# A change to a kernel

A Trainium2 kernel in raw Bass. Each change is traced through the code before it is run; then its result is given, and at the end why.

## The inputs

From the reference program:

~~~python
D_MODEL = 1024
BATCH = 1
SEQ = 512
DEPTH = 2
GRID_W = 64
CTX_LEN = 256
HEAD_DIM = 64
GQA_Q_HEADS = 8
GQA_KV_HEADS = 2
GQA_GROUP = GQA_Q_HEADS // GQA_KV_HEADS
DIFF_HEADS = 4
DIFF_V_DIM = 2 * HEAD_DIM
CONV_CH = 512
CONV_WIDTH = 31
D_FF = -(-8 * D_MODEL // (3 * 256)) * 256
Q_BLOCK = 128
ROPE_THETA = 10000.0
EPS = 1e-6
ATTN_SCALE = HEAD_DIM ** -0.5
GQA_Q_W = GQA_Q_HEADS * HEAD_DIM
GQA_KV_W = GQA_KV_HEADS * HEAD_DIM
DIFF_QK_W = DIFF_HEADS * 2 * HEAD_DIM
DIFF_V_W = DIFF_HEADS * DIFF_V_DIM
CONV_IN_W = 2 * CONV_CH
IN_WIDTHS = (GQA_Q_W, GQA_KV_W, GQA_KV_W, DIFF_QK_W, DIFF_QK_W, DIFF_V_W, CONV_IN_W)
D_IN = sum(IN_WIDTHS)
IN_OFFSETS = tuple(int(v) for v in np.cumsum(IN_WIDTHS)[:-1])
N_BRANCH = 3
kernel_name = "hybrid_gqa_diffattn_conformer_prefix_dit"
~~~

The reference program's inputs, by name, type and shape:

~~~text
x: float32 [1, 512, 1024]
c: float32 [1, 1024]
ctx: float32 [1, 256, 1024]
c_ctx: float32 [1024]
w_mod: float32 [2, 1024, 6144]
b_mod: float32 [2, 6144]
g_norm1: float32 [2, 1024]
w_in: float32 [2, 1024, 3328]
w_gate: float32 [2, 1024, 3072]
b_gate: float32 [2, 3072]
g_q_gqa: float32 [2, 64]
g_k_gqa: float32 [2, 64]
g_q_diff: float32 [2, 64]
g_k_diff: float32 [2, 64]
lambda_q1: float32 [2, 64]
lambda_k1: float32 [2, 64]
lambda_q2: float32 [2, 64]
lambda_k2: float32 [2, 64]
g_subln: float32 [2, 128]
w_dw: float32 [2, 31, 512]
b_dw: float32 [2, 512]
g_conv_ln: float32 [2, 512]
b_conv_ln: float32 [2, 512]
w_a: float32 [2, 512, 1024]
w_b: float32 [2, 512, 1024]
w_c: float32 [2, 512, 1024]
w_out: float32 [2, 1024, 1024]
g_norm2: float32 [2, 1024]
w_ffn_in: float32 [2, 1024, 5632]
w_ffn_out: float32 [2, 2816, 1024]
~~~

## The kernel

This version passes the check below. Parts that the changes do not touch are left out, as marked.

~~~python
from contextlib import ExitStack, contextmanager
import math
import numpy as np
import concourse.bass as bass
from concourse import mybir
F32 = mybir.dt.float32
F32R = mybir.dt.float32r
ALU = mybir.AluOpType
ACT = mybir.ActivationFunctionType
AX_X = mybir.AxisListType.X
P = 128
D = 1024
# ... lines 13 to 15 left out
TOK = LAT + CTX
HEAD = 64
# ... lines 18 to 46 left out
MOD_GROUP = 256
# ... lines 48 to 65 left out
        self.n, self.loops, self.banks = {}, [], banks
    def at(self, name, off=0):
        v = self.n.get(name, 0) + off
        for i, per in self.loops:
            if per.get(name):
                v = i * per[name] + v
        return v
    def pair(self, name, off=0):
        return self.banks[name][self.n.get(name, 0) + off]
    def step(self, name, k=1):
        self.n[name] = self.n.get(name, 0) + k
# ... lines 77 to 110 left out
        for g, (_, n) in enumerate(GROUPS):
# ... lines 112 to 119 left out
def build(nc, xT, vecs, consts, wdw, w_mod, w_in, w_gate, w_br, w_out, w_fi, w_fo, out):
    x_next = nc.dram_tensor("x_next", (P, KC, LAT), F32).ap()
    with ExitStack() as ctx:
# ... lines 123 to 125 left out
        def S(name):
            if name not in sems:
                sems[name] = ctx.enter_context(nc.semaphore("s_" + name))
            return sems[name]
# ... lines 130 to 132 left out
        RB = sb("RB", [P, 2 * KC * TOK], F32R)
        WHI = sb("WHI", [P, SLOTS, KC * P], F32R)
        WLO = sb("WLO", [P, SLOTS, KC * P], F32R)
        STG = sb("STG", [P, STAGES, KC * P], F32)
        X = sb("X", [P, KC, TOK], F32)
# ... lines 138 to 140 left out
        T = sb("T", [P, TOK], F32)
# ... lines 142 to 147 left out
        SCX = sb("SCX", [P, 4 * KC + P - 4], F32R)
# ... lines 149 to 154 left out
        RLN = sb("RLN", [P, 2], F32)
        v4 = lambda t, o, a, b: t[:, o:o + a * b].rearrange("p (a b) -> p a b", b=b)
        cat = lambda t, k, n=TOK: v4(t, k * n, 1, n)[:, 0, :]
        QB = RB[:, 0:4 * TOK].rearrange("p (b s t) -> p b s t", b=2, s=2)
# ... lines 159 to 164 stand in the diff
        PAIR = RB[:, :].rearrange("p (i s t) -> p i s t", i=KC, s=2)
        HOME = [0, 3, 5, 1, 2, 4, 6, 7]
        MOD1 = MOD[:, :, :, :, :].rearrange("p l a k s -> p (l a k s)")
        MM = M[:, 0:KC * TOK].rearrange("p (k t) -> p k t", k=KC)
# ... lines 169 to 174 stand in the diff
        first = [g for i in range(MOD_FIRST // 2) for g in (i, i + MOD_FIRST // 2)]
        LAMS = U[:, 0:VECS - V_LAM]
        SCX4 = SCX[:, 0:4 * KC].rearrange("p (k s) -> p k s", s=4)
        SC = v4(G, 0, KC, 2)
# ... lines 179 to 182 left out
        acc = [ps("acc0", 512), ps("acc1", 512)]
        aux = [ps("aux0", 512), ps("aux1", 512)]
# ... lines 185 to 203 left out
        late = lambda j: j < 3
        pt = lambda j, g: PTS[g % 2 if late(j) else 0]
        def attention_items(l):
            return [(j, i, q, k0) for j in range(HEADS) for i, (q, k0, _) in enumerate(qtiles(l))]
# ... lines 208 to 272 left out
        banks = {"acc": [], "aux": []}
        at = {}
# ... lines 275 to 278 left out
        def _(sp):
            c = Counts(banks)
            def tile(src, n):
                t = c.at("tile")
                s = t % STAGES
                for h, (a, w) in enumerate(halves(n)):
# ... lines 285 to 288 left out
                    sp.dma_start(STG[:, s, a:a + w], src[:, a:a + w]).then_inc(S(f"w_load{s}_{h}"), 16)
# ... lines 290 to 297 left out
            sp.dma_start(X[:, :, :], xT).then_inc(S("x"), 16)
# ... lines 299 to 301 left out
            for l in range(DEPTH):
                for t in [0, 2, 1, 3, *range(4, 10)]:
                    tile(w_in[l, t], KC * P)
                    if l and t == 3:
                        sp.wait_ge(S("x_done"), l)
                        sp.dma_start(x_next, X[:, :, 0:LAT]).then_inc(S("saved"), 16)
# ... lines 308 to 313 left out
                for kind, b, j in merge_order(l):
# ... lines 315 to 321 left out
                    if kind == "branch" and (b, j) == (2, KC - 1):
                        sp.wait_ge(S("madd"), madds(l, 2, AHEAD[l][-1]))
                        sp.wait_ge(S("c_split"), CC * (l + 1))
                        if l == 0:
                            sp.dma_start(X[:, :, :], xT).then_inc(S("x"), 16)
                        else:
                            sp.wait_ge(S("saved"), 16)
                            sp.dma_start(X[:, :, 0:LAT], x_next).then_inc(S("x"), 16)
# ... lines 330 to 344 left out
            for j in range(KC):
                sp.wait_ge(S("x_out"), j + 1)
                sp.dma_start(out[:, j, :], X[:, j, 0:LAT]).then_inc(S("stored"), 16)
            sp.wait_ge(S("stored"), 16 * KC)
        @block.gpsimd
        def _(pool):
# ... lines 351 to 387 left out
        def _(pe):
# ... lines 389 to 392 left out
            def open_acc():
                b = 1 - (in_use[-1] if in_use else banks["acc"][-1][0] if banks["acc"] else 1)
                in_use.append(b)
                n = opened["acc"][b]
                opened["acc"][b] = n + 1
                pe.wait_ge(S(f"acc_free{b}"), n + 1)
                return acc[b]
            def close_acc(mm, b):
                mm.then_inc(S("acc_full"), 1)
                in_use.remove(b)
                banks["acc"].append((b, opened["acc"][b] - 1))
                c.step("acc")
            def open_aux(more=0):
# ... lines 406 to 408 left out
                pe.wait_ge(S(f"aux_free{b}"), n + 1)
                return aux[b]
            def close_aux(mm):
                mm.then_inc(S("aux_full"), 1)
# ... lines 413 to 415 left out
            def wait_free(kind, *uses):
                for u in uses:
                    b, n = banks[kind][u]
                    pe.wait_ge(S(f"{kind}_free{b}"), n + 2)
# ... lines 420 to 425 left out
            def tile(kn, moving, rngs, ready=None, between=None, name=None, where=None, gate=False):
                s = c.at("tile") % SLOTS
                where = where or (len(rngs) - 1, kn // 2)
                for n, (a, w) in enumerate(rngs):
                    dst = open_aux() if gate else open_acc()
                    for k in range(kn):
# ... lines 432 to 437 left out
                        mm = product(dst[:, 0:w], WHI[:, s, k * P:(k + 1) * P], WLO[:, s, k * P:(k + 1) * P],
# ... lines 439 to 446 left out
            def tile_pair(rngs, others, ready, name, other, sem="h_ready"):
# ... lines 448 to 450 left out
                for k in range(KC):
# ... lines 452 to 455 left out
                    for i, (dst, (a, w)) in enumerate([*zip(dsts, rngs), *zip(odsts, others)]):
                        s = (t + (i >= len(rngs))) % SLOTS
                        mm = product(dst[:, 0:w], WHI[:, s, k * P:(k + 1) * P], WLO[:, s, k * P:(k + 1) * P],
# ... lines 459 to 491 left out
            def tile_chunks(name, rngs):
                s = c.at("tile") % SLOTS
                for n, (a, w) in enumerate(rngs):
                    dst = open_acc()
                    for k in range(KC):
                        if n == 0 and k in (0, KC // 2):
                            wait_half(k // (KC // 2))
                        mm = product(dst[:, 0:w], WHI[:, s, k * P:(k + 1) * P], WLO[:, s, k * P:(k + 1) * P],
# ... lines 500 to 507 left out
            def mod_half(q):
# ... lines 509 to 513 left out
                for k in range(4):
                    if k % 2 == 0:
                        wait_half(k // 2)
                    for w in (WHI, WLO):
                        mm = nc.tensor.matmul(sco[0][:, row:row + MOD_GROUP], SCX[:, 4 * (4 * q + k):4 * (4 * q + k) + P],
                                              w[:, s, k * MOD_GROUP:(k + 1) * MOD_GROUP],
                                              start=(q == k == 0 and w is WHI), stop=(q == 1 and k == 3 and w is WLO))
                mm.then_inc(S("mod_full"), 1)
# ... lines 522 to 547 left out
            def scores(l, g, j, q, k0):
# ... lines 549 to 552 left out
                for a, w, o in ([(0, LAT, 0), (LAT, CTX, LAT)] if k0 == 0 else [(LAT, CTX, 0)]):
                    for n, (x, y) in enumerate(((0, 0), (0, 1), (1, 0))):
                        for m in range(2):
                            h = slice(m * HEAD, m * HEAD + HEAD)
                            mm = nc.tensor.matmul(sco[m][:, o:o + w], QB[h, j % 2, x, q:q + P], KB[h, kv, y, a:a + w],
                                                  start=n == 0, stop=n == 2)
                            if n == 2 and (k0 or a):
                                mm.then_inc(S(f"scored{m}"), 1)
                c.step("sc")
            def turn_probs(name, slot, k0):
                c.step("pn")
                pe.wait_ge(S("pn"), c.at("pn"))
                ks = list(range(k0, 6))
                for i, part in enumerate([ks[0:3], ks[3:6]] if k0 == 0 else [ks]):
# ... lines 567 to 571 left out
            def weigh(name, j, g, k0, turned):
                kv = kv_buffer(j)
                wait_free("aux", *turned)
                dst = open_acc()
                for k in range(k0, 6):
                    mm = product(dst[:, 0:256], VB[:, kv, 0, k, :], VB[:, kv, 1, k, :],
# ... lines 578 to 583 stand in the diff
                close_aux(nc.tensor.matmul(open_aux()[:, 0:256], ONES, OSQ, start=True, stop=True))
            def attention(l):
                items = attention_items(l)
                n = n_tok(l)
                parts = lambda k0: 2 if k0 == 0 else 1
# ... lines 589 to 591 left out
                def slot(j, s):
                    for _ in range(FILL[l, kind_of(j + 1)][s]):
# ... lines 594 to 598 left out
                    if s == ends["q"] + 1:
                        head_sums(0, n, (l, j + 1, "qs"), uses("q"))
                    if j + 1 >= 4 and s == ends["k"] + 1:
                        head_sums(1, TOK, (l, j + 1, "ks"), uses("k"))
                    if j + 1 >= 4 and s == ends["v"] + 1:
                        turn_v((l, j + 1, "vt"), uses("v"))
                scores(l, 0, *items[0][0:1], *items[0][2:4])
                for g, (j, i, q, k0) in enumerate(items):
                    if i == 0:
                        chunks = project(j + 1)
                    after = items[g + 1] if g + 1 < len(items) else None
# ... lines 610 to 613 left out
                    if j < 4:
                        turn_probs((l, g, 1), 2 * (g % 2) + 1, k0)
                    if g and items[g - 1][0] >= 4 and items[g - 1][1] % 2:
                        sub_sums((l, g - 1, "ss"), at[l, g - 1, "o"])
                    if i == 0:
# ... lines 619 to 629 stand in the diff
                    slot(j, 2 * i + 1)
                sub_sums((l, g, "ss"), at[l, g, "o"])
                at["attention", l] = dict(c.n)
            def norm_sums(n, src):
                for a, w in halves(n):
                    dst = open_acc()
                    close_acc(nc.tensor.matmul(dst[:, 0:w], ONES, src[:, a:a + w], start=True, stop=True), acc.index(dst))
            def norm(l, k, n):
                c.step("nsq", KC)
                if (l, k) == (0, 0):
                    c.step("nadd", KC)
                    pe.wait_ge(S("nadd"), c.at("nadd"))
                    norm_sums(n, T)
# ... lines 643 to 646 left out
                for dst, (a, w, _) in zip(dsts, norm_parts(n)):
                    nc.tensor.matmul(dst[:, 0:w], ONES, MM[:, 0, a:a + w], start=True, stop=False)
                pe.wait_ge(S("nsq"), c.at("nsq"))
                for i, (dst, (a, w, _)) in enumerate(zip(dsts, norm_parts(n))):
                    at["sums", l, k, i] = c.at("aux")
                    close_aux(nc.tensor.matmul(dst[:, 0:w], ONES, MM[:, KC - 1, a:a + w], start=False, stop=True))
            def first_rows(n):
# ... lines 654 to 656 left out
                for k in range(KC):
                    mm = nc.tensor.matmul(sco[0][0:2, 512 * (n % 2):512 * (n % 2) + MOD_GROUP], SC[:, k, :],
                                          FIRST[:, 2 * n + k // 4, k % 4 * MOD_GROUP:(k % 4 + 1) * MOD_GROUP],
                                          start=k == 0, stop=k == KC - 1)
                mm.then_inc(S("f_full"), 1)
# ... lines 662 to 759 left out
        def _(act):
# ... lines 761 to 774 left out
            def hi():
# ... lines 776 to 782 left out
                for h, (a, w) in enumerate(halves(n)):
                    act.wait_ge(S(f"w_load{g}_{h}"), t // STAGES * 16 + 16)
                    nc.scalar.activation(WHI[:, s, a:a + w], STG[:, g, a:a + w], ACT.Copy).then_inc(S("w_hi"), 1)
                split.step("tile")
            def fn(dst, src, f, sem=None, **kw):
                ins = nc.scalar.activation(dst, src, f, **kw)
                if sem:
                    ins.then_inc(S(sem), 1)
                return ins
            def exp_set():
                nc.scalar.preload_act_table_set("natural_log_exp_and_others")
            def take(use):
                act.wait_ge(S("acc_full"), use + 2)
                return banks["acc"][use][0]
            def take_aux(use):
                act.wait_ge(S("aux_full"), use + 1)
                return banks["aux"][use][0]
            def evac_norm(l, p, use, a, w, g, kind="acc"):
                b = take(use) if kind == "acc" else take_aux(use)
# ... lines 802 to 805 left out
            def norm_factor(name, n, is_q):
# ... lines 807 to 809 left out
                for i, (a, w) in enumerate(halves(n)):
                    u = at[name, i]
                    b = take_aux(u)
                    fn(R[:, a:a + w], aux[b][:, 0:w], ACT.Ln, scale=1.0 if is_q else 1.0 / HEAD,
                       bias=EC[:, 1:2] if is_q else EC[:, 0:1], sem=f"aux_free{b}")
                    act.wait_ge(S(f"aux_free{b}"), banks["aux"][u][1] + 2)
                fn(R[:, 0:n], R[:, 0:n], ACT.Exp, scale=-0.5, sem="rs")
            def normed_hi(dst, p, n):
                c.step("y")
                act.wait_ge(S("y"), c.at("y"))
                fn(dst[:, 0, 0:n], XG[:, p, 0:n], ACT.Copy, sem="qhi")
# ... lines 821 to 826 stand in the diff
                    fn(VB[:, kv, 0, 3 * i:3 * i + 3, :], v4(aux[b], 0, 3, P), ACT.Copy, sem="vhi")
            def evac_conv_a(l, ch, use, a, w):
                act.wait_ge(S("u_zero"), l + 1)
                b = take(use)
                ps_ = conv_pieces(a, w)
                for k, (s, o, m) in enumerate(ps_):
                    fn(U[:, ch * UW + PAD + o:ch * UW + PAD + o + m], acc[b][:, s - a:s - a + m], ACT.Copy,
                       sem=f"acc_free{b}" if k == len(ps_) - 1 else "ua")
            def exp(m, g, k0):
                slot = 2 * (g % 2) + m
                n = TOK if k0 == 0 else CTX
# ... lines 838 to 849 stand in the diff
                    kk = slice(3 * i, 3 * i + 3) if k0 == 0 else slice(4, 6)
                    m = 3 if k0 == 0 else 2
                    fn(dst[0][:, kk, col:col + P], v4(aux[b], 0, m, P), ACT.Copy, sem="pth")
            def sub_factor(l, g):
                u = at[l, g, "ss"]
                b = take_aux(u)
                o = ORS[:, g // 2 % 2, :]
                fn(o, aux[b][:, 0:256], ACT.Ln, scale=1.0 / P, bias=EC[:, 0:1], sem=f"aux_free{b}")
                act.wait_ge(S(f"aux_free{b}"), banks["aux"][u][1] + 2)
                fn(o, o, ACT.Exp, scale=-0.5, sem="orr")
            def evac_gate(l, b, j, use, dst, a, w):
                o = V_BGATE + 24 * l + 8 * b + j
                acc_ = b == 0
                bank = take(use) if acc_ else take_aux(use)
                fn(dst, (acc if acc_ else aux)[bank][:, 0:w], ACT.Identity, bias=V[:, o:o + 1],
                   sem=f"{'acc' if acc_ else 'aux'}_free{bank}")
            def branch_hi(l, k):
                if k >= 4:
                    act.wait_ge(S("od"), 4 * nb(0) * (l > 0) + (k - 3) * nb(l))
                fn(PAIR[:, HOME[k], 0, 0:n_tok(l)], X[:, k, 0:n_tok(l)], ACT.Copy, sem="bhi")
# ... lines 870 to 874 left out
            def attention(l):
                items = attention_items(l)
                n = n_tok(l)
                def slot(j, s):
# ... lines 879 to 897 left out
                    for t, r, done in ends[s]:
# ... lines 899 to 912 left out
                        else:
                            evac_copy(XS[:, 1, a:a + w], u, w)
                            if done:
                                act.wait_ge(S(f"acc_free{banks['acc'][u][0]}"), banks["acc"][u][1] + 2)
# ... lines 917 to 920 left out
                    if s == last["q"] + 1:
                        norm_factor((l, j, "qs"), n, True)
                    if j >= 4 and s == last["k"] + 1:
                        norm_factor((l, j, "ks"), TOK, False)
                    if j >= 4 and s == last["v"] + 1:
                        values_hi((l, j, "vt"), kv_buffer(j))
                exp(0, 0, 0)
                exp(1, 0, 0)
                for g, (j, i, q, k0) in enumerate(items):
                    after = items[g + 1] if g + 1 < len(items) else None
                    turned_hi((l, g, 0), pt(j, g), 0 if j < 4 else P * (i % 2), k0)
                    if after:
                        exp(0, g + 1, after[3])
                        exp(1, g + 1, after[3])
                    slot(j + 1, 2 * i)
# ... lines 936 to 946 stand in the diff
                        fn(OSQ, acc[b][:, 0:256], ACT.Square, sem=f"acc_free{b}")
                    if g and items[g - 1][0] >= 4 and items[g - 1][1] % 2:
                        sub_factor(l, g - 1)
                    if j >= 4:
# ... lines 951 to 953 left out
                    if j == HEADS - 1:
# ... lines 955 to 959 left out
                        if g == len(items) - 1:
# ... lines 961 to 964 left out
            def mod_row():
# ... lines 966 to 969 left out
                fn(MROW[g % 2], sco[0][0:4, 512 * (g % 2):512 * (g % 2) + MOD_GROUP], ACT.Copy, sem="mod_row")
                c.step("mod")
                c.step("modt", 2)
            def square(l, j, n):
                wait_read(act, c, "acc", *range(1, nr(l) + 1))
                fn(MM[:, j, 0:n], X[:, j, 0:n], ACT.Square, sem="nsq")
            def square_out(l, j, n):
                for i in range(nr(l)):
                    kind = "aux" if j else "acc"
                    b, before = banks[kind][at[(l, "out", j), i]]
                    act.wait_ge(S(f"{kind}_free{b}"), before + 2)
                fn(MM[:, j, 0:n], X[:, j, 0:n], ACT.Square, sem="nsq")
            gated = []
            def gate(l, b, j):
                for r, (a, w) in enumerate(ranges(l, False)):
                    if gated:
                        u = at[(*gated[-1], "br"), r]
                        act.wait_ge(S(f"acc_free{banks['acc'][u][0]}"), banks["acc"][u][1] + 2)
# ... lines 988 to 990 left out
                    fn(G[:, a:a + w], aux[bank][:, 0:w], ACT.Sigmoid, bias=V[:, o:o + 1], sem=f"aux_free{bank}")
# ... lines 992 to 1004 left out
            def conv_root(l):
                w0 = conv_width(l)
                for i, (a, w) in enumerate(conv_halves(l)):
                    u = at["conv", l, 1, i]
                    b_ = take(u)
                    fn(U[:, UW + a:UW + a + w], acc[b_][:, 0:w], ACT.Ln, scale=1.0 / CONV_CH, bias=EC[:, 0:1], sem=f"acc_free{b_}")
                    act.wait_ge(S(f"acc_free{b_}"), banks["acc"][u][1] + 2)
                fn(U[:, UW:UW + w0], U[:, UW:UW + w0], ACT.Exp, scale=-0.5, sem="lrs")
            def conv_out(l, ch):
# ... lines 1014 to 1019 left out
                for s, o, m in conv_pieces(0, n_tok(l)):
                    fn(like(l, PAIR[:, HOME[ch], 0, s:s + m]), XC_piece(l, ch, o, m), ACT.Copy, sem="chi")
            def merged_hi(l, k):
                act.wait_ge(S("madd"), madds(l, 2, k))
                fn(H[:, 0, k, 0:n_tok(l)], MM[:, k, 0:n_tok(l)], ACT.Copy, sem="mhi")
            def root_parts(l, k, n):
                for i, (a, w, _) in enumerate(norm_parts(n)):
                    u = at["sums", l, k, i]
                    b = take_aux(u)
                    fn(R[:, a:a + w], aux[b][:, 0:w], ACT.Ln, scale=1.0 / D, bias=EC[:, 0:1], sem=f"aux_free{b}")
                    act.wait_ge(S(f"aux_free{b}"), banks["aux"][u][1] + 2)
                    fn(R[:, a:a + w], R[:, a:a + w], ACT.Exp, scale=-0.5, sem="nrs")
            def norm_root(n):
                for i, (a, w) in enumerate(halves(n)):
                    b = wait_acc()
                    fn(R[:, a:a + w], acc[b][:, 0:w], ACT.Ln, scale=1.0 / D, bias=EC[:, 0:1], sem=f"acc_free{b}")
                    act.wait_ge(S(f"acc_free{b}"), c.pair("acc", -1)[1] + 2)
# ... lines 1037 to 1043 left out
            def norm(l, k, n):
# ... lines 1045 to 1057 left out
                for j in range(1, KC):
# ... lines 1059 to 1065 left out
                    fn(H[:, 0, j, 0:n], MM[:, j, 0:n], ACT.Copy, sem="nhi")
# ... lines 1067 to 1079 left out
            fn(SCX4[:, :, 0:2], SC[:, :, :], ACT.Copy, sem="scx_hi")
# ... lines 1081 to 1084 left out
            def first_row(n):
# ... lines 1086 to 1088 left out
                fn(FROW[n % 2], sco[0][0:2, 512 * (n % 2):512 * (n % 2) + MOD_GROUP], ACT.Copy, sem="f_row")
# ... lines 1090 to 1092 left out
            for j in range(KC):
                fn(MM[:, j, :], X[:, j, :], ACT.Square, sem="nsq")
            first_row(2)
            first_row(3)
            for l in range(DEPTH):
# ... lines 1098 to 1107 left out
                norm_factor((l, 0, "ks"), TOK, False)
                normed_hi(KB[:, 0, :, :], 1, TOK)
                hi()
                act.wait_ge(S("qk"), qk_count(l, 0) - 1)
                for r, (a, w) in enumerate(wide):
                    evac_copy(XG[:, 1, a:a + w], at[(l, 0, "v"), r], w)
# ... lines 1114 to 1120 stand in the diff
                if l:
                    act.wait_ge(S("saved"), 16)
                attention(l)
                for b in range(2):
                    for j in range(KC):
# ... lines 1126 to 1135 left out
                        if b == 0 and j < EARLY:
                            for i in ([0, 1] if j == 0 else [j + 1] if j + 1 < EARLY else []):
                                bank, before = banks["acc"][at[(l, HEADS, f"m{i}"), nr(l) - 1]]
                                act.wait_ge(S(f"acc_free{bank}"), before + 2)
# ... lines 1140 to 1185 left out
                act.wait_ge(S(f"aux_free{bank}"), before + 2)
# ... lines 1187 to 1219 left out
                for g, (k0, m) in enumerate(GROUPS):
                    for f in range(m):
# ... lines 1222 to 1225 left out
                        for i, (a, w) in enumerate(slim):
                            bb, m_ = c.pair("acc", -1 if l else -2)
                            act.wait_ge(S(f"acc_free{bb}"), m_ + 2)
                            b_ = wait_acc()
                            fn(G[:, a:a + w], acc[b_][:, 0:w], ACT.Silu, sem=f"acc_free{b_}")
# ... lines 1231 to 1237 left out
                        for i, (a, w) in enumerate(slim):
                            if (g, f) == (0, 0):
                                bb, m_ = banks["aux"][at[(l, "up", 1), i]]
                                act.wait_ge(S(f"aux_free{bb}"), m_ + 2)
# ... lines 1242 to 1245 left out
                            fn(BR[:, 0, f, a:a + w], T[:, a:a + w], ACT.Copy, sem="midh")
# ... lines 1247 to 1259 left out
        def _(dve):
            c = Counts(banks)
# ... lines 1262 to 1270 left out
            def tt(dst, a, b, op):
                return nc.vector.tensor_tensor(dst, a, b, op)
            def rope(p, uses, kind="acc"):
                for u in uses:
                    b, n = banks[kind][u]
# ... lines 1276 to 1279 left out
                tt(G[:, 0:LAT], G[:, 0:LAT], SIN, ALU.mult).then_inc(S("rope"), 1)
                tt(XG[:, p, 0:LAT], XG[:, p, 0:LAT], COS, ALU.mult).then_inc(S("rope"), 1)
                c.step("rope", 2)
                dve.wait_ge(S("rope"), c.at("rope"))
                tt(XG[:, p, 0:LAT], XG[:, p, 0:LAT], G[:, 0:LAT], ALU.add).then_inc(S("rope2"), 1)
                c.step("rope2")
            def normed(p, n):
                dve.wait_ge(S("rope2"), c.at("rope2"))
                c.step("rs")
                dve.wait_ge(S("rs"), c.at("rs"))
                tt(XG[:, p, 0:n], XG[:, p, 0:n], R[:, 0:n], ALU.mult).then_inc(S("y"), 1)
                c.step("y")
            def normed_lo(dst, p, n):
# ... lines 1293 to 1298 stand in the diff
                    c.step("vhi")
                    dve.wait_ge(S("vhi"), c.at("vhi"))
                    tt(VB[:, kv, 1, 3 * i:3 * i + 3, :], v4(aux[b], 0, 3, P), VB[:, kv, 0, 3 * i:3 * i + 3, :].bitcast(F32),
                       ALU.subtract).then_inc(S(f"aux_free{b}"), 1)
            def maximum(m, g, k0):
# ... lines 1304 to 1308 left out
            def turned_lo(name, dst, col, k0):
                for i in range(2 if k0 == 0 else 1):
                    b, _ = banks["aux"][at[name, i]]
                    c.step("pth")
                    dve.wait_ge(S("pth"), c.at("pth"))
                    kk = slice(3 * i, 3 * i + 3) if k0 == 0 else slice(4, 6)
                    m = 3 if k0 == 0 else 2
                    tt(dst[1][:, kk, col:col + P], v4(aux[b], 0, m, P), dst[0][:, kk, col:col + P].bitcast(F32),
                       ALU.subtract).then_inc(S(f"aux_free{b}"), 1)
# ... lines 1318 to 1324 left out
            def diff_probs(l, g, k0):
# ... lines 1326 to 1335 left out
                nc.vector.scalar_tensor_tensor(PR[:, s, 0:n], PR[:, s + 1, 0:n], RLN[:, g % 2:g % 2 + 1], PR[:, s, 0:n],
                                               ALU.mult, ALU.add).then_inc(S("pn"), 1)
# ... lines 1338 to 1342 left out
            def gate_conv(l, ch):
                c.step("sig")
                dve.wait_ge(S("sig"), c.at("sig"))
                for s, o, m in conv_pieces(0, n_tok(l)):
                    u = U[:, ch * UW + PAD + o:ch * UW + PAD + o + m]
                    tt(u, u, XS[:, 1, s:s + m], ALU.mult).then_inc(S("glu"), 1)
            def branch_lo(l, k):
# ... lines 1350 to 1352 left out
                tt(PAIR[:, HOME[k], 1, 0:n], X[:, k, 0:n], PAIR[:, HOME[k], 0, 0:n].bitcast(F32), ALU.subtract).then_inc(S("bsplit"), 1)
# ... lines 1354 to 1362 left out
            def conv_taps(l, count):
                w0 = conv_width(l)
                for _ in range(count):
# ... lines 1366 to 1372 left out
                    nc.vector.scalar_tensor_tensor(o, like(l, U[:, ch * UW + t:ch * UW + t + w0]), WDW[:, l, ch, t:t + 1], o,
                                                   ALU.mult, ALU.add).then_inc(S("tap"), 1)
                    c.step("tap")
                    last_tap[l, ch] = c.at("tap")
            def attention(l):
                items = attention_items(l)
                n = n_tok(l)
                def slot(j, s):
# ... lines 1381 to 1396 left out
                    if j >= 4 and s == last["v"] + 1:
                        values_lo((l, j, "vt"), kv_buffer(j))
# ... lines 1399 to 1403 left out
                for g, (j, i, q, k0) in enumerate(items):
                    after = items[g + 1] if g + 1 < len(items) else None
                    if after:
                        maximum(0, g + 1, after[3])
                    turned_lo((l, g, 0), pt(j, g), 0 if j < 4 else P * (i % 2), k0)
# ... lines 1409 to 1412 left out
                    if j < 4 and not late(j):
                        turned_lo((l, g, 1), pt(j, g), P, k0)
# ... lines 1415 to 1417 left out
                        diff_probs(l, g + 1, after[3])
                    if late(j):
                        turned_lo((l, g, 1), pt(j, g), P, k0)
                    if j >= 4:
# ... lines 1422 to 1430 stand in the diff
                            branch_lo(l, i)
                        if g == len(items) - 1:
                            branch_lo(l, 3)
                            branch_lo(l, 4)
                sub_norm(l, g, j, q)
                c.n.update((k, at["attention", l][k]) for k in ("acc", "aux"))
            def mod_group(g):
# ... lines 1438 to 1442 left out
                tt(dst, src[:, :, 0:2], bias, ALU.add).then_inc(S("mod_part"), 1)
                dve.wait_ge(S("mod_part"), c.at("mod"))
                tt(dst, src[:, :, 2:4], dst, ALU.add).then_inc(S("mod_sum"), 1)
            def first_sum(n):
                g = first[n]
                dve.wait_ge(S("f_turned"), n + 1)
                tt(MOD1[:, g * 4:g * 4 + 4], sco[1][:, 512 * (n % 2):512 * (n % 2) + 4], V[:, V_BMOD + g * 4:V_BMOD + g * 4 + 4],
                   ALU.add).then_inc(S("f_sum"), 1)
            def first_gain(i):
                ks = slice(2 * i, 2 * i + 2)
                dve.wait_ge(S("f_sum"), 2 * i + 2)
                nc.vector.scalar_tensor_tensor(A[:, 0, 0, ks, :], MOD[:, 0, SC1, ks, :], 1.0, v4(V, V_G, KC, 2)[:, ks, :],
                                               ALU.add, ALU.mult).then_inc(S("f_gain"), 1)
            def gained(l, k, j, n):
                for a, w, s in norm_parts(n):
# ... lines 1458 to 1460 left out
                    nc.vector.scalar_tensor_tensor(MM[:, j, a:a + w], X[:, j, a:a + w], A[:, l, k, j, s:s + 1], R[:, a:a + w],
                                                   ALU.mult, ALU.mult).then_inc(S("ngm"), 1)
            def gained_lo(l, k, j, n):
                pieces = norm_parts(n)
                for i, (a, w, s) in enumerate(pieces):
# ... lines 1466 to 1468 left out
                    nc.vector.scalar_tensor_tensor(H[:, 1, j, a:a + w], MM[:, j, a:a + w], sh, H[:, 0, j, a:a + w].bitcast(F32),
                                                   ALU.add, ALU.subtract).then_inc(S("h_ready" if i == len(pieces) - 1 else "h_part"), 1)
            def norm(l, k, n):
                if (l, k) != (0, 0):
                    dve.wait_ge(S("mod_sum"), c.at("mod") + 1)
                    nc.vector.scalar_tensor_tensor(
                        A[:, l, k, :, :], MOD[:, l, SC1 if k == 0 else SC2, :, :], 1.0,
                        v4(V, V_G + (2 * l + k) * KC * 2, KC, 2), ALU.add, ALU.mult).then_inc(S("mod_gain"), 1)
# ... lines 1477 to 1483 left out
                def lo(j):
                    c.step("nhi")
                    dve.wait_ge(S("nhi"), c.at("nhi"))
                    tt(H[:, 1, j, 0:n], MM[:, j, 0:n], H[:, 0, j, 0:n].bitcast(F32), ALU.subtract).then_inc(S("h_ready"), 1)
# ... lines 1488 to 1500 left out
                for j in range(1, KC):
                    tt(MM[:, j, 0:n], X[:, j, 0:n], R[:, 0:n], ALU.mult).then_inc(S("ntm"), 1)
# ... lines 1503 to 1513 left out
            def residual(l, j, rngs, part, paired=False):
                for i, (a, w) in enumerate(rngs):
# ... lines 1516 to 1523 left out
                    for k, (s, m, st) in enumerate(ps_):
                        nc.vector.scalar_tensor_tensor(
                            X[:, j, s:s + m], src[:, s - a:s - a + m], MOD[:, l, part, j, st:st + 1],
                            X[:, j, s:s + m], ALU.mult, ALU.add).then_inc(S(f"{kind}_free{b}" if k == len(ps_) - 1 else "xpart"), 1)
            def all_evacuated():
                for back in (1, 2):
                    b, n = c.pair("acc", -back)
                    dve.wait_ge(S(f"acc_free{b}"), n + 2)
# ... lines 1532 to 1537 left out
            tt(SCX4[:, :, 2:4], SC[:, :, :], SCX4[:, :, 0:2].bitcast(F32), ALU.subtract).then_inc(S("scx"), 1)
            for l in range(DEPTH):
                for m in range(2):
                    o = (l * 4 + m * 2) * HEAD
                    tt(G[:, 512 + (2 * l + m) * HEAD:512 + (2 * l + m + 1) * HEAD], LAMS[:, o:o + HEAD], LAMS[:, o + HEAD:o + 2 * HEAD], ALU.mult).then_inc(S("lam_mul"), 1)
            dve.wait_ge(S("lam_mul"), 4)
            for i in range(4):
                nc.vector.tensor_reduce(LM[:, i:i + 1], G[:, 512 + i * HEAD:512 + (i + 1) * HEAD], AX_X, ALU.add).then_inc(S("lam"), 1)
            dve.wait_ge(S("lam_exp"), 1)
            for l in range(DEPTH):
                init = 0.8 - 0.6 * math.exp(-0.3 * l)
                tt(LM[:, 12 + l:13 + l], LM[:, 9 + 2 * l:10 + 2 * l], LM[:, 8 + 2 * l:9 + 2 * l], ALU.subtract).then_inc(S("lam_sub"), 1)
                dve.wait_ge(S("lam_sub"), l + 1)
                nc.vector.tensor_scalar(NEGLAM[:, l:l + 1], LM[:, 12 + l:13 + l], -init, None, ALU.add).then_inc(S("lam_neg"), 1)
# ... lines 1552 to 1554 left out
            for i in range(KC):
                c.step("nsq")
                dve.wait_ge(S("nsq"), c.at("nsq"))
                own("nadd", tt(T[:, :], T[:, :], MM[:, i, :], ALU.add))
# ... lines 1559 to 1562 left out
            for l in range(DEPTH):
# ... lines 1564 to 1568 left out
                    dve.wait_ge(S("wdw"), 16)
                    dve.wait_ge(S("wdw_zero"), 1)
                rope(1, [at[(l, 0, "k"), r] for r in range(len(wide))])
                normed(1, TOK)
                normed_lo(KB[:, 0, :, :], 1, TOK)
# ... lines 1574 to 1580 stand in the diff
                        u = at[(l, b, j, "br"), r]
                        bank, before = banks["acc"][u]
                        gate = G[:, a:a + w]
                        if b == 0 and j < EARLY:
                            gate = MM[:, 4 + j, a:a + w]
# ... lines 1586 to 1589 left out
                        else:
                            gb, gn = banks["aux"][at[(l, b, j, "gate"), r]]
                            dve.wait_ge(S(f"aux_free{gb}"), gn + 2)
                        dve.wait_ge(S("acc_full"), u + 2)
                        if b == 0:
                            tt(MM[:, j, a:a + w], gate, acc[bank][:, 0:w], ALU.mult).then_inc(S(f"acc_free{bank}"), 1)
                        else:
                            dve.wait_ge(S("madd"), c.at("madd") + 1)
                            tt(T[:, a:a + w], gate, acc[bank][:, 0:w], ALU.mult).then_inc(S(f"acc_free{bank}"), 1)
                            dve.wait_ge(S(f"acc_free{bank}"), before + 2)
                            tt(MM[:, j, a:a + w], MM[:, j, a:a + w], T[:, a:a + w], ALU.add).then_inc(S("madd"), 1)
# ... lines 1601 to 1604 left out
                def merged_lo(k):
                    c.step("mhi")
                    dve.wait_ge(S("mhi"), c.at("mhi"))
                    tt(H[:, 1, k, 0:n], MM[:, k, 0:n], H[:, 0, k, 0:n].bitcast(F32), ALU.subtract).then_inc(S("msplit"), 1)
                w0 = conv_width(l)
                for b in range(2):
                    for j in range(KC):
                        conv_taps(l, MERGE_TAPS[l][KC * b + j])
                        mod_groups(at["turned", l, b, j])
# ... lines 1614 to 1619 left out
                tt(sum_, XC(l, 0), XC(l, 1), ALU.add).then_inc(S("lad"), 1)
                c.step("lad")
                for ch in (2, 3):
                    dve.wait_ge(S("lad"), c.at("lad"))
                    tt(sum_, sum_, XC(l, ch), ALU.add).then_inc(S("lad" if ch == 2 else "lsum"), 1)
                    if ch == 2:
                        c.step("lad")
                mod_groups(at["turned", l, "mean"])
                means = [banks["acc"][at["conv", l, 0, i]] for i in range(2)]
                for ch in range(CC):
                    for i, (a, w) in enumerate(conv_halves(l)):
# ... lines 1631 to 1635 left out
                        ins.then_inc(S(f"acc_free{b_}" if ch == CC - 1 else "lc0" if i == 0 else "lcen"), 1)
                for b_, before in means:
                    dve.wait_ge(S(f"acc_free{b_}"), before + 2)
# ... lines 1639 to 1646 left out
                mod_groups(at["turned", l, "root"])
                dve.wait_ge(S("lrs"), l + 1)
                for ch in range(CC):
                    tt(XC(l, ch), XC(l, ch), like(l, U[:, UW:UW + w0]), ALU.mult).then_inc(S("lnx"), 1)
                for ch in range(CC):
                    for s, o, m in conv_pieces(0, n):
# ... lines 1653 to 1655 left out
                        tt(like(l, PAIR[:, HOME[ch], 1, s:s + m]), XC_piece(l, ch, o, m),
                           like(l, PAIR[:, HOME[ch], 0, s:s + m]).bitcast(F32), ALU.subtract).then_inc(S("c_split" if last else "clo"), 1)
# ... lines 1658 to 1661 left out
                    mod_groups(at["turned", l, 2, j])
# ... lines 1663 to 1677 left out
                for g, (k0, m) in enumerate(GROUPS):
                    for f in range(m):
                        mod_groups(at["turned", l, "up", g, f])
                        c.step("acc", nr(l))
                        for i, (a, w) in enumerate(slim):
                            name = "mid_chunks" if i == len(slim) - 1 else "mid_half"
                            if (g, f) == (0, 0):
                                b_, before = banks["acc"][at[(l, "up", 0), i]]
                                dve.wait_ge(S(f"acc_free{b_}"), before + 2)
# ... lines 1687 to 1690 left out
                                tt(T[:, a:a + w], G[:, a:a + w], aux[b_][:, 0:w], ALU.mult).then_inc(S(f"aux_free{b_}"), 1)
                            else:
# ... lines 1693 to 1695 left out
                                tt(T[:, a:a + w], G[:, a:a + w], acc[b_][:, 0:w], ALU.mult).then_inc(S(f"acc_free{b_}"), 1)
# ... lines 1697 to 1702 left out
                        mod_groups(at["turned", l, "down", g, j])
# ... lines 1704 to 1772 left out
~~~

## The check

Each version is built for the chip and then run in the instruction-level simulator with its race detector on. The run must end, and the outputs must be finite and agree with the reference within bounds. A version can fail by a data race, a semaphore race, a deadlock, NaN or inf, wrong values, a read of memory that it has not written, or a refusal by the build. The simulator fills memory that was never written with NaN and refuses most reads of bytes that still belong to an earlier tile.

## Change 1, to the kernel above

~~~diff
--- before.py
+++ after.py
@@ -159,6 +159,7 @@
         KB = RB[:, 4 * TOK:8 * TOK].rearrange("p (b s t) -> p b s t", b=2, s=2)
         VB = RB[:, 8 * TOK:12 * TOK].rearrange("p (b s k d) -> p b s k d", b=2, s=2, k=6)
         PT = RB[:, 12 * TOK:16 * TOK].rearrange("p (s k q) -> p s k q", s=2, k=6)
+        VG = RB[:, 8 * TOK:10 * TOK].rearrange("p (k m s d) -> p k m s d", k=6, m=2, s=2)
         PTS = [[PT[:, s] for s in range(2)],
                [v4(RB, o * TOK, 6, 256) for o in (6, 10)]]
         BR = RB[:, :].rearrange("p (s k t) -> p s k t", s=2, k=KC)
@@ -169,6 +170,7 @@
         PR = M[:, 0:4 * TOK].rearrange("p (n t) -> p n t", n=4)
         XG = M[:, 4 * TOK:6 * TOK].rearrange("p (n t) -> p n t", n=2)
         XS = M[:, 6 * TOK:8 * TOK].rearrange("p (n t) -> p n t", n=2)
+        OTH = T[:, 512:768].rearrange("p (n q) -> p n q", n=2)
         OSQ, ORS = T[:, 512:768], T[:, 0:512].rearrange("p (n q) -> p n q", n=2)
         MROW = [R[0:4, 64 + MOD_GROUP * i:64 + MOD_GROUP * (i + 1)] for i in range(2)]
         FROW = [G[0:2, 16 + 256 * i:16 + 256 * (i + 1)] for i in range(2)]
@@ -578,6 +580,20 @@
                                  pt(j, g)[0][:, k, :], pt(j, g)[1][:, k, :], k == k0, k == 5)
                 at[name] = c.at("acc")
                 close_acc(mm, acc.index(dst))
+            def weigh_grouped(name, j, g, k0, turned):
+                wait_free("aux", *turned)
+                dst = open_acc()
+                for m in range(2):
+                    qs = slice(m * P, m * P + P)
+                    for k in range(k0, 6):
+                        both = VG[:, k, m, :, :].rearrange("p s d -> p (s d)")
+                        if k < 5:
+                            nc.tensor.matmul(dst[:, qs], both, pt(j, g)[0][:, k, qs], start=k == k0, stop=False)
+                        nc.tensor.matmul(dst[0:HEAD, qs], VG[:, k, m, 0, :], pt(j, g)[1][:, k, qs], start=False, stop=False)
+                        if k == 5:
+                            mm = nc.tensor.matmul(dst[:, qs], both, pt(j, g)[0][:, k, qs], start=False, stop=True)
+                at[name] = c.at("acc")
+                close_acc(mm, acc.index(dst))
             def sub_sums(name, use):
                 wait_free("acc", use)
                 at[name] = c.at("aux")
@@ -619,11 +635,11 @@
                         wait_free("aux", *(at[(l, 0 if j < 4 else j, "vt"), a] for a in range(2)))
                     if g and late(items[g - 1][0]):
                         k1 = items[g - 1][3]
-                        weigh((l, g - 1, "o"), items[g - 1][0], g - 1, k1,
+                        weigh_grouped((l, g - 1, "o"), items[g - 1][0], g - 1, k1,
                               [at[(l, g - 1, m), p] for m in range(2) for p in range(parts(k1))])
                     if j < 4 and not late(j):
                         slot(j, 2 * i + 1)
-                        weigh((l, g, "o"), j, g, k0, [at[(l, g, m), p] for m in range(2) for p in range(parts(k0))])
+                        weigh_grouped((l, g, "o"), j, g, k0, [at[(l, g, m), p] for m in range(2) for p in range(parts(k0))])
                         continue
                     if j >= 4 and i % 2:
                         weigh((l, g, "o"), j, g, k0, [at[(l, e, 0), p] for e in (g - 1, g) for p in range(parts(k0))])
@@ -821,6 +837,11 @@
             def evac_copy(dst, use, w, sem=None):
                 b = take(use)
                 fn(dst, acc[b][:, 0:w], ACT.Copy, sem=f"acc_free{b}")
+            def grouped_values_hi(name):
+                for i in range(2):
+                    b = take_aux(at[name, i])
+                    fn(VG[:, 3 * i:3 * i + 3, :, 0, :], aux[b][:, 0:3 * P].rearrange("p (k m d) -> p k m d", k=3, m=2),
+                       ACT.Copy, sem="vhi")
             def values_hi(name, kv):
                 for i in range(2):
                     b = take_aux(at[name, i])
@@ -838,12 +859,11 @@
                 act.wait_ge(S(f"max{m}"), c.at(f"sc{m}") + 1)
                 fn(PR[:, slot, 0:n], sco[m][:, 0:n], ACT.Exp, bias=NM[:, slot:slot + 1], accum_out=L[:, slot:slot + 1], sem="exp" if m else "exp0")
                 c.step(f"sc{m}")
-            def grouped_out(l, g, j, q):
+            def grouped_out(l, g):
                 b = take(at[l, g, "o"])
                 for m in range(2):
-                    rows = slice(m * HEAD, m * HEAD + HEAD)
-                    fn(X[rows, j, q:q + P], acc[b][rows, m * P:(m + 1) * P], ACT.Copy,
-                       sem=f"acc_free{b}" if m else "oraw")
+                    fn(OTH[m * HEAD:m * HEAD + HEAD, g % 2, :], acc[b][HEAD - m * HEAD:2 * HEAD - m * HEAD, m * P:(m + 1) * P],
+                       ACT.Copy, sem="oth")
             def turned_hi(name, dst, col, k0):
                 for i in range(2 if k0 == 0 else 1):
                     b = take_aux(at[name, i])
@@ -936,11 +956,11 @@
                     if j < 4:
                         turned_hi((l, g, 1), pt(j, g), P, k0)
                     if g and late(items[g - 1][0]):
-                        grouped_out(l, g - 1, items[g - 1][0], items[g - 1][2])
+                        grouped_out(l, g - 1)
                     if j < 4:
                         slot(j + 1, 2 * i + 1)
                         if not late(j):
-                            grouped_out(l, g, j, q)
+                            grouped_out(l, g)
                     elif i % 2:
                         b = take(at[l, g, "o"])
                         fn(X[:, j, q - P:q + P], acc[b][:, 0:256], ACT.Copy, sem="oraw")
@@ -1114,7 +1134,7 @@
                 norm_factor((l, 0, "qs"), n, True)
                 normed_hi(QB[:, 0, :, :], 0, n)
                 hi()
-                values_hi((l, 0, "vt"), 0)
+                grouped_values_hi((l, 0, "vt"))
                 for r, (a, w) in enumerate(slim):
                     evac_conv_a(l, 0, at[(l, 0, "a"), r], a, w)
                 hi()
@@ -1293,6 +1313,22 @@
                 c.step("qhi")
                 dve.wait_ge(S("qhi"), c.at("qhi"))
                 tt(dst[:, 1, 0:n], XG[:, p, 0:n], dst[:, 0, 0:n].bitcast(F32), ALU.subtract).then_inc(S("qk"), 1)
+            def grouped_values_lo(name):
+                for i in range(2):
+                    b, _ = banks["aux"][at[name, i]]
+                    c.step("vhi")
+                    dve.wait_ge(S("vhi"), c.at("vhi"))
+                    ks = slice(3 * i, 3 * i + 3)
+                    tt(VG[:, ks, :, 1, :], aux[b][:, 0:3 * P].rearrange("p (k m d) -> p k m d", k=3, m=2),
+                       VG[:, ks, :, 0, :].bitcast(F32), ALU.subtract).then_inc(S(f"aux_free{b}"), 1)
+            def grouped_add(l, g, j, q):
+                b, _ = banks["acc"][at[l, g, "o"]]
+                for m in range(2):
+                    rows = slice(m * HEAD, m * HEAD + HEAD)
+                    c.step("oth")
+                    dve.wait_ge(S("oth"), c.at("oth"))
+                    tt(X[rows, j, q:q + P], acc[b][rows, m * P:(m + 1) * P], OTH[rows, g % 2, :],
+                       ALU.add).then_inc(S(f"acc_free{b}" if m else "oadd"), 1)
             def values_lo(name, kv):
                 for i in range(2):
                     b, _ = banks["aux"][at[name, i]]
@@ -1422,9 +1458,13 @@
                         slot(j + 1, 2 * i)
                     if g and items[g - 1][0] >= 4 and items[g - 1][1] % 2:
                         sub_norm(l, g - 1, items[g - 1][0], items[g - 1][2])
+                    if g and late(items[g - 1][0]):
+                        grouped_add(l, g - 1, items[g - 1][0], items[g - 1][2])
                     front, behind = HEAD_TAPS[l][j][i] if j in HEAD_TAPS[l] else (0, 0)
                     conv_taps(l, front)
                     slot(j + 1, 2 * i + 1)
+                    if j < 4 and not late(j):
+                        grouped_add(l, g, j, q)
                     conv_taps(l, behind)
                     if j == HEADS - 1:
                         if i < 3:
@@ -1574,7 +1614,7 @@
                 rope(0, [at[(l, 0, "q"), r] for r in range(len(slim))], "aux" if paired(l, 0) else "acc")
                 normed(0, n)
                 normed_lo(QB[:, 0, :, :], 0, n)
-                values_lo((l, 0, "vt"), 0)
+                grouped_values_lo((l, 0, "vt"))
                 attention(l)
                 def merge(b, j):
                     for r, (a, w) in enumerate(slim):
~~~

### Trace

1. Hunks in order.
 - `VG` views RB columns 8*TOK to 10*TOK as (k m s d).
 - `OTH` views T[:, 512:768] as two 128-column slots.
 - `weigh_grouped` is new on PE: an acc bank, VG, `pt`.
 - Two PE calls move from `weigh` to `weigh_grouped`.
 - `grouped_values_hi` on ACT writes VG s=0, semaphore `vhi`.
 - `grouped_out` now writes OTH with `oth`. It no longer writes X or increments `oraw` and `acc_free`.
 - Its two ACT calls are reshaped, and the values call is swapped.
 - `grouped_values_lo` and `grouped_add` are new on DVE: VG s=1, and X, `oth`, `oadd`, `acc_free`.
 - `grouped_add` is called for g-1 when late, and for g when j is 3. The DVE values call is swapped.

2. Shapes. With TOK = 768 (CTX 256 + LAT 512), VG holds 2*768 = 1536 = 6*2*2*64 elements. These are the same bytes as VB buffer 0 (8*TOK to 10*TOK). The late PTS areas start at 6*TOK and 10*TOK and take 6*256 = 1536 each, so they cover 6..8 and 10..12 TOK. They leave VG alone. `VG[:, k, m, :, :]` is 128 contiguous columns: hi 64, then lo 64.

3. Who writes VG? ACT copies aux columns 0:384 as (k=3, m=2, d=64) to s=0, and DVE subtracts into s=1. Each i adds one `vhi`, and DVE steps one per i. The final `aux_free{b}` increment is unchanged, and PE's `wait_free("aux", ... "vt" ...)` closes both halves before the first weighing. Closed.

4. Accumulation. For k0=0, m=0, k=0, `both` with start=True writes all 128 rows of columns 0:128. The `dst[0:HEAD, qs]` matmul then adds hi times pt_lo to rows 0:64. k=1..4 repeat this. At k=5 the lo product comes first and `both` closes with stop=True. For k0=4 the start falls at k=4, which is below 5, so it exists. Does the start of m=1 damage m=0? The Trainium skill's PSUM page says that `first_mm` clears bits of the bank and not data. The m=0 group is already complete and gets no further adds, so its sums stand.

5. Algebra. The m=0 result is rows 0:64 plus rows 64:128 of columns 0:128. ACT for m=0 reads acc rows 64:128 into OTH rows 0:64, and DVE adds acc rows 0:64. For m=1, ACT reads acc rows 0:64 of columns 128:256 into OTH rows 64:128, and DVE adds acc rows 64:128. Hi·hi, hi·lo and lo·hi are all present, so the values are right. ACT and DVE may both read PSUM. DVE has one PSUM input and one SBUF input, and the outputs are in SBUF.

6. Semaphore counts. `oth` rises 2 per item and DVE steps 2: for g=0 the waits are 1 and 2, for g=1 they are 3 and 4. The counter persists across layers. `acc_free{b}` still rises once per use, now from DVE m=1. `oraw` loses its j<4 increments. Any wait on it would stand in the left-out `sub_norm` lines, and no printed line waits on it, so nothing is claimed.

7. OTH reuse. ACT writes slot g%2 again at g+2. Could DVE still be reading g? `open_acc` takes the acc bank that is not in use, or with none in use the one not closed last, and waits for the bank's free count, so before weighing g+2 PE has reopened the bank of g, which needs the DVE m=1 increment. `acc_full` then carries that to ACT. The later OSQ use of the same columns is reached through the same chain. Closed.

8. X moves from ACT to DVE. `branch_hi(l, k)` for k<4 has no wait of its own. It is called at j=7, after ACT has taken many acc uses that PE could open only after the j<4 adds. In layer 1 the saved DMA is ordered before ACT's `oth`, hence before the add. Both orders hold.

9. Deadlock. At a late item PE runs `weigh_grouped(g-1)` and then the odd slot. ACT runs `grouped_out(g-1)` before its odd slot, and DVE runs `grouped_add(g-1)` before `slot(j + 1, 2 * i + 1)`. At j=3 PE does slot then weigh, and ACT and DVE also do slot, then out or add. The first j=3 item handles g-1 first on all three. No cycle is visible.

10. The two readers of one acc bank. ACT issues two copies:
 `acc[b][HEAD - m*HEAD:2*HEAD - m*HEAD, m*P:(m+1)*P]`, each with `sem="oth"`.
 DVE, inside its m loop, does `c.step("oth")`, the wait, then reads `acc[b][rows, ...]`.
 For g=0, ACT m=0 reads rows 64:128 and lifts `oth` to 1. DVE m=0 waits for 1 and starts reading rows 0:64, quadrants 0 and 1. ACT m=1 is next on its queue and reads rows 0:64, quadrants 0 and 1, of the same bank. Does anything keep them apart? ACT m=1 has no wait between the copies. DVE waits for `oth` 2 only before its m=1 add. The swapped rows place exactly these two in the same quadrants, although their columns differ (0:128 against 128:256).

11. Is a pair of reads harmless? The skill's PSUM page says that a ScalarE read and a VectorE read of one bank × quadrant collide, at disjoint columns too, and give wrong data with an error. The printed passing pairs are separated: `turned_lo` waits for `pth` of the same bank's only copy, and `values_lo` likewise for `vhi`. Here the first add is released one copy too early. It recurs for every item of j 0 to 3, in both layers.

12. Weighing. Values, counts, OTH reuse and the X hand-over all close. The remaining fault is the unordered ACT m=1 read against the DVE m=0 read of one bank and quadrants, first met at item g=0 of layer 0. The remaining doubt is whether the detector flags two reads. The forecast is a PSUM bank conflict, reported as a data race.

Verdict before the run: it fails with a data race (chance of passing: 30 in 100).

### Result

The version failed with a data race.

~~~text
PsumBankConflict: PSUM bank conflict (core 0): DVE READ(acc1) and the earlier Activation READ(acc1) both use PSUM bank 1, partitions 0-31, and nothing orders them: the earlier instruction is Activation instruction #93 and engine DVE is only synchronized with Activation instructions through #92.
Prior Instruction I-19809 : ACT Activation out=[dt.float32@T_set+49664:[[768, 64], [1, 128]]] in=[dt.float32@acc1_set+128:[[512, 64], [1, 128]], 0, 1, 0] func=ActivationFunctionType.Copy  update:S[s_oth]++1
Current Instruction I-24520 : DVE TensorTensor wait:S[s_oth]>=1 out=[dt.float32@X_set:[[6144, 64], [1, 128]]] in=[dt.float32@acc1_set:[[512, 64], [1, 128]], dt.float32@T_set+512:[[768, 64], [1, 128]]] op=AluOpType.add  update:S[s_oadd]++1
~~~

## Trying a fix

Steps 10 and 11 found it. The Activation READ #93, the `+128` columns of `acc1`, is the `m=1` copy of `grouped_out`; the DVE READ waits only `s_oth` >= 1, covered by #92. `grouped_add` must await both copies before either add.

~~~diff
--- before.py
+++ after.py
@@ -1324,8 +1324,8 @@
             def grouped_add(l, g, j, q):
                 b, _ = banks["acc"][at[l, g, "o"]]
+                c.step("oth", 2)
+                dve.wait_ge(S("oth"), c.at("oth"))
                 for m in range(2):
                     rows = slice(m * HEAD, m * HEAD + HEAD)
-                    c.step("oth")
-                    dve.wait_ge(S("oth"), c.at("oth"))
                     tt(X[rows, j, q:q + P], acc[b][rows, m * P:(m + 1) * P], OTH[rows, g % 2, :],
                        ALU.add).then_inc(S(f"acc_free{b}" if m else "oadd"), 1)
~~~

DVE now waits for 2, 4, 6 and so on, one wait per item, so both ACT reads of the bank are finished before either add reads it. ACT needs nothing from DVE between its two copies, so the wait adds no cycle. The total of `oth` and the release by `acc_free{b}` are unchanged. The remaining risk is a later fault that the first hid, such as a left-out line that counts `oraw`. Chance of passing: 82 in 100.

The patched version passed the check.

The pass bears out the missing order, and every changed line was tested in this one run; the patched version was not run on a chip. The patch cures the fault: each add needs one copy for its data and the other clear of its quadrants. It gives up the first add's overlap with the `m=1` copy, which was the collision itself. All of the change stays, and the printed lines show no other place to mend.

## Why change 1 failed

The deciding rule, in the message and in the Trainium skill's PSUM page, is that bank and quadrant count, not address, and that two reads conflict too.

Before the change `grouped_out` alone emptied the bank of a grouped item. Both of its reads were on ACT, and the second one freed the bank, so no read by DVE could meet them.

A chip would be harmed if the reads overlap: the page measured error 1004 and mostly wrong data for ScalarE-read with VectorE-read.

The trace in hindsight. The forecast made before the run of the change was right. Step 10 decided it, and step 11 supplied the rule that reads against reads count. The detector doubt of step 12 is settled: it flags two reads. Step 6 left `oraw` waits to the omitted `sub_norm` lines, and step 8 placed ACT's `branch_hi` call at j=7 in omitted lines. The patched version's pass found no fault in either, nor in the OTH reuse of step 7. The recurrence for all items of j 0 to 3 follows from the code; the failing run stopped at its first conflict.

To carry over. When the evacuation of a PSUM bank is split between ScalarE and VectorE, check that every ScalarE read and every VectorE read of the same bank and quadrant are ordered, in either direction. Where VectorE reads second, as here, its wait must cover each ScalarE read of that bank and quadrant that is not itself ordered after the VectorE read. Semaphores that protect the SBUF operand of each half need not do so, and disjoint columns do not help.
